# A change to a kernel

A Trainium2 kernel in Tile. Each change is traced through the code before it is run; then its result is given, and at the end why.

## The inputs

From the reference program:

~~~python
D_MODEL = 1024
BATCH = 1
SEQ = 2048
DEPTH = 1
HEAD_DIM = 64
BLOCK = 128
SWA_Q_HEADS = 8
SWA_KV_HEADS = 2
SWA_GROUP = SWA_Q_HEADS // SWA_KV_HEADS
WINDOW = 128
SWA_WIDTH = SWA_Q_HEADS * HEAD_DIM
KV_WIDTH = SWA_KV_HEADS * HEAD_DIM
LRU_WIDTH = D_MODEL // 4
LRU_BLOCKS = 8
LRU_BLOCK_W = LRU_WIDTH // LRU_BLOCKS
CONV_WIDTH = 4
LRU_C = 8.0
FOX_HEADS = 4
FOX_WIDTH = FOX_HEADS * HEAD_DIM
D_MIX = SWA_WIDTH + LRU_WIDTH + FOX_WIDTH
OFF_KA = SWA_WIDTH
OFF_VA = OFF_KA + KV_WIDTH
OFF_XB = OFF_VA + KV_WIDTH
OFF_GB = OFF_XB + LRU_WIDTH
OFF_QC = OFF_GB + LRU_WIDTH
OFF_KC = OFF_QC + FOX_WIDTH
OFF_VC = OFF_KC + FOX_WIDTH
OFF_FC = OFF_VC + FOX_WIDTH
IN_COLS = OFF_FC + FOX_HEADS
IN_SPLITS = (OFF_KA, OFF_VA, OFF_XB, OFF_GB, OFF_QC, OFF_KC, OFF_VC, OFF_FC)
N_GROUPS = 4
EXPERTS_PER_GROUP = 4
N_EXPERTS = N_GROUPS * EXPERTS_PER_GROUP
TOP_K = 2
D_EXPERT = 256
EPS = 1e-6
F32 = jnp.float32
kernel_name = 'hymba_style_hybrid_swa_rglru_fox_hmoe_adaln'
~~~

The reference program's inputs, by name, type and shape:

~~~text
x: float32 [1, 2048, 1024]
c: float32 [1, 1024]
w_mod: float32 [1, 1024, 6144]
b_mod: float32 [1, 6144]
norm_mix: float32 [1, 1024]
norm_ffn: float32 [1, 1024]
w_in: float32 [1, 1024, 2052]
w_out: float32 [1, 1024, 1024]
out_gain: float32 [1, 1024]
sinks: float32 [1, 8]
conv_w: float32 [1, 4, 256]
conv_b: float32 [1, 256]
lru_wa: float32 [1, 8, 32, 32]
lru_ba: float32 [1, 256]
lru_wx: float32 [1, 8, 32, 32]
lru_bx: float32 [1, 256]
lru_lam: float32 [1, 256]
fox_bf: float32 [1, 4]
w_router_group: float32 [1, 1024, 4]
b_router_group: float32 [1, 4]
w_router_expert: float32 [1, 1024, 16]
b_router_expert: float32 [1, 16]
w_gate: float32 [1, 16, 1024, 256]
w_up: float32 [1, 16, 1024, 256]
w_down: float32 [1, 16, 256, 1024]
norm_final: float32 [1024]
~~~

## The kernel

This version passes the check below. Parts that the changes do not touch are left out, as marked.

~~~python
import numpy as np
from contextlib import ExitStack
import concourse.bass as bass
import concourse.bacc as _bacc
import concourse.tile as _tile
from concourse import mybir as _mybir
from concourse._compat import with_exitstack
from concourse.bass_utils import run_bass_kernel_spmd as _run
F32 = _mybir.dt.float32
F32R = _mybir.dt.float32r
BF16 = _mybir.dt.bfloat16
I32 = _mybir.dt.int32
AF = _mybir.ActivationFunctionType
ALU = _mybir.AluOpType
AX = _mybir.AxisListType
PSUM = bass.MemoryType.PSUM
DRAM = bass.MemoryType.DRAM
D = 1024
S = 2048
NT = S // 128
NC = S // 512
KD = D // 128
NV = 6 * 64 + 4
NE = 16
NG = 4
NL = NE + NG
EPS = 1e-6
NEG = -1.0e30
def bview(ap, parts=128):
    return bass.AP(tensor=ap.tensor, offset=ap.offset, ap=[[0, parts]] + [list(a) for a in ap.ap][1:])
@with_exitstack
def tile_kernel(ctx, tc, A, out, dbg=None):
    nc = tc.nc
    dbg = dbg or {}
    pers = ctx.enter_context(tc.tile_pool(name="pers", bufs=1))
    dram = ctx.enter_context(tc.tile_pool(name="dram", bufs=1, space=DRAM))
    ps = ctx.enter_context(tc.tile_pool(name="ps", bufs=2, space=PSUM))
    V, G, ACT, PE, SP = nc.vector, nc.gpsimd, nc.scalar, nc.tensor, nc.sync
    def f32(ap):
        return ap.bitcast(F32)
    def mm(o, l, r, first, last):
        PE.matmul(o, l, r, start=first, stop=last)
    qa_d = dram.tile([2, 512, S], F32, name="qa_d")
    ka_d = dram.tile([2, 128, S], F32, name="ka_d")
    qc_d = dram.tile([2, 256, S], F32, name="qc_d")
    kc_d = dram.tile([2, 256, S], F32, name="kc_d")
    v_d = dram.tile([S, 768], F32, name="v_d")
    cum_d = dram.tile([4, S], F32, name="cum_d")
    y_d = dram.tile([8, 128, S], F32, name="y_d")
    mod_d = dram.tile([4, D], F32, name="mod_d")
    x1_d = dram.tile([S + 256, D], F32, name="x1_d")
    h2_d = dram.tile([S + 128, D], F32, name="h2_d")
    list_d = dram.tile([NL * S, 2], I32, name="list_d")
    jmp = pers.tile([128, 128], F32, name="jmp")
    G.iota(jmp, pattern=[[1, 128]], base=0, channel_multiplier=-1, allow_small_or_imprecise_dtypes=True)
    ident = pers.tile([128, 128], F32, name="ident")
    V.tensor_scalar(ident, jmp, 0.0, None, op0=ALU.is_equal)
    ones = pers.tile([128, 128], F32, name="ones")
    V.memset(ones, 1.0)
    rp = ctx.enter_context(tc.tile_pool(name="rp", bufs=1, reuse_waits="tile"))
    def rt(i, dt, *shape):
        return rp.tile([128] + list(shape), dt, name=f"R{i}", tag=f"R{i}")
    def bank(tag):
        return ps.tile([128, 512], F32, name=tag, tag=tag, bufs={"sc": 3, "tp": 3, "pv": 2}[tag])
    def rsqrt(pool, v, r, n, tag):
        t = pool.tile([128, n], I32, name=tag + "_t", tag=tag + "_t")
        V.tensor_scalar(t, v.bitcast(I32), 1, None, op0=ALU.logical_shift_right)
        V.tensor_scalar(r.bitcast(I32), t, -1.0, 1597463007.0, op0=ALU.mult, op1=ALU.add)
        u = pool.tile([128, n], F32, name=tag + "_u", tag=tag + "_u")
        for _ in range(3):
            V.tensor_tensor(u, r, r, op=ALU.mult)
            V.scalar_tensor_tensor(u, u, -0.5, v, op0=ALU.mult, op1=ALU.mult)
            V.scalar_tensor_tensor(r, u, 1.5, r, op0=ALU.add, op1=ALU.mult)
    def softplus_neg(pool, z, o, n, tag):
        a = pool.tile([128, n], F32, name=tag + "_a", tag=tag + "_a")
        b = pool.tile([128, n], F32, name=tag + "_b", tag=tag + "_b")
        s2 = pool.tile([128, n], F32, name=tag + "_s2", tag=tag + "_s2")
        ACT.activation(a, z, AF.Abs)
        ACT.activation(a, a, AF.Exp, scale=-1.0)
        V.tensor_scalar(b, a, 2.0, None, op0=ALU.add)
        V.reciprocal(b, b)
        V.tensor_tensor(b, a, b, op=ALU.mult)
        V.tensor_tensor(s2, b, b, op=ALU.mult)
# ... lines 84 to 86 left out
        V.scalar_tensor_tensor(a, a, 2.0, b, op0=ALU.add, op1=ALU.mult)
        V.tensor_scalar(b, z, -1.0, 0.0, op0=ALU.mult, op1=ALU.max)
        V.tensor_tensor(o, a, b, op=ALU.add)
    def split(hi, lo, src, lo_eng=None):
        ACT.activation(hi, src, AF.Copy)
        (lo_eng or V).tensor_tensor(lo, src, f32(hi), op=ALU.subtract)
    H = S // 2
    with ExitStack() as p1:
        hp = p1.enter_context(tc.tile_pool(name="hT", bufs=1, reuse_waits="tile"))
        wk = p1.enter_context(tc.tile_pool(name="wk1", bufs=2, reuse_waits="tile"))
        hT = [[[rt(c * 8 + x * 4 + i, F32R, 2, 512) for i in range(4)] for x in range(2)] for c in range(2)]
        def hhi(c, k, sl=slice(None)):
            return hT[c][0][k // 2][:, k % 2, sl]
        def hlo(c, k, sl=slice(None)):
            return hT[c][1][k // 2][:, k % 2, sl]
        wnum = [0]
        AB = hp.tile([128, 16], F32, name="AB")
        halo = hp.tile([128, 2, 3], F32, name="halo")
        hlast = hp.tile([128, 2], F32, name="hlast")
        clast = hp.tile([32, 1], F32, name="clast")
        wg = hp.tile([128, 2, 2, 128], F32, name="wg")
        sp4 = hp.tile([128, 2], F32, name="sp4")
        sp8 = hp.tile([128, 2], F32, name="sp8")
        ca = hp.tile([128, KD], F32, name="ca")
        cT = hp.tile([128, KD], F32, name="cT")
        gm = hp.tile([128, KD], F32, name="gm")
        convp = hp.tile([128, 2, 5], F32, name="convp")
        lrub = hp.tile([128, 2, 3], F32, name="lrub")
        bf = hp.tile([128, 4], F32, name="bf")
# ... lines 116 to 121 left out
        def w_load(i):
            w = wk.tile([128, KD, 128], F32, name="wraw")
            SP.dma_start(w, A["w_inT"][i])
            return w
        def w_split(w):
            o = 16 + wnum[0] % 4 * 2
            wnum[0] += 1
            hi, lo = rt(o, F32R, KD, 128), rt(o + 1, F32R, KD, 128)
            split(hi, lo, w)
            return hi, lo
        xq = {}
        def x_load(hf, c):
            xq[hf, c] = []
            for t in range(4):
                x = wk.tile([128, D], F32, name="x", bufs=4)
                r0 = hf * H + c * 512 + t * 128
                SP.dma_start(x, A["x"][r0:r0 + 128, :])
                xq[hf, c].append(x)
        def x_norm(hf, c):
            ssq = wk.tile([128, 4], F32, name="ssq")
            rs = wk.tile([128, 4], F32, name="rs")
            for t, x in enumerate(xq[hf, c]):
                sq = wk.tile([128, D], BF16, name="sq", bufs=1)
                ACT.activation(sq, x, AF.Square, accum_out=ssq[:, t:t + 1])
            V.tensor_scalar(ssq, ssq, 1.0 / D, EPS, op0=ALU.mult, op1=ALU.add)
            rsqrt(wk, ssq, rs, 4, "rq")
            for t, x in enumerate(xq[hf, c]):
                G.tensor_scalar(x, x, rs[:, t:t + 1], 1.0, op0=ALU.mult, op1=ALU.mult)
        def x_k(hf, c, k):
            p = bank("tp")
            for t, x in enumerate(xq[hf, c]):
                PE.transpose(p[:, t * 128:(t + 1) * 128], x[:, k * 128:(k + 1) * 128], ident)
            h = wk.tile([128, 512], F32, name="hraw")
            V.tensor_scalar(h, p, AB[:, 8 + k:9 + k], AB[:, k:k + 1], op0=ALU.mult, op1=ALU.add)
            split(hhi(c, k), hlo(c, k), h, G if k % 2 else V)
        ACT.activation(ca, cT, AF.Silu)
        with tc.tile_pool(name="mod", bufs=1, reuse_waits="tile") as mp:
            acc = mp.tile([128, 2 * D], F32, name="acc")
# ... lines 160 to 162 left out
            for k in range(KD):
                w = mp.tile([128, 2 * D], F32, name="wm", bufs=4)
# ... lines 165 to 177 left out
            sp = mp.tile([128, 2], F32, name="sp")
# ... lines 179 to 181 left out
        lp = p1.enter_context(tc.tile_pool(name="lru", bufs=2, reuse_waits="tile"))
        vp = p1.enter_context(tc.tile_pool(name="vf", bufs=1, reuse_waits="tile"))
# ... lines 184 to 187 left out
        def proj(wh, wl, c):
            p = bank("sc")
            for k in range(KD):
                mm(p, wh[:, k, :], hhi(c, k), k == 0, False)
                mm(p, wh[:, k, :], hlo(c, k), False, False)
                mm(p, wl[:, k, :], hhi(c, k), False, k == KD - 1)
            return p
        lt = {}
        def xb_evac(c, h, p):
            b = lp.tile([128, 515], F32, name="xb", bufs=4)
            lt["xb", c, h] = b
            V.tensor_copy(b[:, 0:3], halo[:, h, :])
            ACT.activation(b[:, 3:515], p, AF.Copy)
            V.tensor_copy(halo[:, h, :], b[:, 512:515])
        def gb_evac(c, h, p):
            b = lp.tile([128, 512], F32, name="gb", bufs=4)
            lt["gb", c, h] = b
            ACT.activation(b, p, AF.Gelu_apprx_tanh)
        def lru_a(c, h):
            xb = lt["xb", c, h]
            xc = lp.tile([128, 512], F32, name="xc")
            lt["xc", c, h] = xc
            V.tensor_scalar(xc, xb[:, 0:512], convp[:, h, 0:1], convp[:, h, 4:5], op0=ALU.mult, op1=ALU.add)
            for k in range(1, 4):
                V.scalar_tensor_tensor(xc, xb[:, k:k + 512], convp[:, h, k:k + 1], xc, op0=ALU.mult, op1=ALU.add)
        def lru_b(c, h):
            ra = lp.tile([128, 512], F32, name="ra")
            lt["ra", c, h] = ra
            for g, dst in ((0, ra), (1, lt["xb", c, h][:, 0:512])):
                p = bank("pv")
                mm(p, wg[:, h, g, :], lt["xc", c, h], True, True)
                ACT.activation(dst, p, AF.Sigmoid, bias=lrub[:, h, g:g + 1])
        def lru_c(hf, c):
            tts = [lp.tile([128, 512], F32, name="tt") for h in range(2)]
# ... lines 222 to 236 left out
        def mod_sec(sec):
            ac = wk.tile([128, D], F32, name="ac", bufs=1)
            G.memset(ac, 0.0)
            G.dma_start(ac[0:1, :], A["b_mod"][:, sec * D:(sec + 1) * D])
            for k in range(KD):
                w = wk.tile([128, D], F32, name="x", bufs=4)
                SP.dma_start(w, A["w_mod"][k * 128:(k + 1) * 128, sec * D:(sec + 1) * D])
                V.scalar_tensor_tensor(ac, w, ca[:, k:k + 1], ac, op0=ALU.mult, op1=ALU.add)
            return ac
        def mod_out(sec, ac):
            for n in range(2):
                sl = slice(n * 512, (n + 1) * 512)
                p = bank("pv")
                mm(p[0:32, :], ones[:, 0:32], ac[:, sl], True, True)
                r = wk.tile([1, 512], F32, name="hraw")
                ACT.activation(r, p[0:1, :], AF.Copy)
                if sec == 4:
                    g2 = wk.tile([1, 512], F32, name="hraw")
                    G.dma_start(g2, A["norm_ffn"][:, sl])
                    V.scalar_tensor_tensor(r, r, 1.0, g2, op0=ALU.add, op1=ALU.mult)
                G.dma_start(mod_d[sec - 2:sec - 1, sl], r)
        jobs = [(ka_d, 0, 1.0, 8)] + [(qa_d, i, 0.125, 9 + i) for i in range(4)] + \
               [(kc_d, 0, 1.0, 4), (kc_d, 1, 1.0, 5), (qc_d, 0, 0.125, 6), (qc_d, 1, 0.125, 7)]
        NJ = len(jobs)
        wvh = vp.tile([128, KD, NV], F32R, name="wvh")
        wvl = vp.tile([128, KD, NV], F32R, name="wvl")
        def wv_k(k):
            wv = vp.tile([128, NV], F32, name="wv", bufs=2)
            SP.dma_start(wv, A["w_vf"][k * 128:(k + 1) * 128, :])
            split(wvh[:, k, :], wvl[:, k, :], wv)
        for hf in range(2):
# ... lines 268 to 293 left out
            for j, (dst, ct, scl, _) in enumerate(jobs):
# ... lines 295 to 299 left out
                for c in range(2):
                    p = proj(wh, wl, c)
                    hi = wk.tile([128, 512], F32R, name="ehi")
                    lo = wk.tile([128, 512], F32R, name="elo")
# ... lines 304 to 324 left out
            fz = vp.tile([128, 8, 4], F32, name="fz")
            if hf == 0:
                wt = []
            for t in range(8):
# ... lines 329 to 336 left out
                v = wk.tile([128, 6, 2, 64], F32R, name="v")
# ... lines 338 to 351 left out
            lf = vp.tile([128, 8, 32], F32, name="lf")
            V.memset(lf, 0.0)
            lz = vp.tile([128, 32], F32, name="lz")
            softplus_neg(vp, fz.rearrange("p t h -> p (t h)"), lz, 32, "spf")
            V.tensor_copy(lf[:, :, 0:4], lz.rearrange("p (t h) -> p t h", h=4))
            zz = vp.tile([32, 4, 128], F32, name="zz")
            V.memset(zz, 1.0)
            V.memset(zz[:, :, 0:1], 0.0)
            for c in range(2):
# ... lines 361 to 363 left out
                ls = wk.tile([32, 512], F32, name="hraw")
                V.tensor_tensor_scan(ls, zz.rearrange("p t k -> p (t k)"), p[0:32, :], 0.0, op0=ALU.mult, op1=ALU.add)
                l3 = ls.rearrange("p (t k) -> p t k", k=128)
                of = vp.tile([32, 5], F32, name="of")
# ... lines 368 to 370 left out
                cs = wk.tile([32, 4, 128], F32, name="hraw")
# ... lines 372 to 374 left out
    with ExitStack() as p2:
        wk = p2.enter_context(tc.tile_pool(name="wk2", bufs=2, reuse_waits="tile"))
        cmask = wk.tile([128, 128], F32, name="cmask", bufs=1)
        V.tensor_scalar(cmask, jmp, 0.0, NEG, op0=ALU.is_gt, op1=ALU.mult)
        sink = wk.tile([128, 8], F32, name="sink", bufs=1)
        G.dma_start(sink, bview(A["sinks"]))
        SK = [[rt(i * 2 + x, F32R, 2, 384) for x in range(2)] for i in range(2)]
        SV = [rt(4 + i, F32R, 3, 256) for i in range(2)]
        bias = [rt(6 + i, F32, 4, 256) for i in range(2)]
        SQ = [[rt(8 + i * 2 + kv, F32R, 4, 256) for kv in range(2)] for i in range(2)]
        SY = [rt(12 + i, F32, 4, 256) for i in range(2)]
        ST = [rt(14 + i, F32, 4, 256) for i in range(2)] + [wk.tile([128, 4, 256], F32, name="st2", bufs=1)]
        HD = [[rt(16 + 2 * i + x, F32R, 1024) for x in range(2)] for i in range(4)] + \
             [[wk.tile([128, 1024], F32R, name=f"hd{x}", bufs=1) for x in range(2)]]
        ROW = [[wk.tile([128, n], F32, name=f"row{i}_{r}", bufs=1) for r in range(4)] for i, n in ((0, 1536), (1, 2048))]
        dist, msk, msk2 = (ST[2][:, i, :] for i in range(3))
        G.iota(dist, pattern=[[-1, 256]], base=128, channel_multiplier=1, allow_small_or_imprecise_dtypes=True)
        V.tensor_scalar(msk, dist, 0.0, NEG, op0=ALU.is_lt, op1=ALU.mult)
        V.tensor_scalar(msk2, dist, 128.0, NEG, op0=ALU.is_ge, op1=ALU.mult)
        V.tensor_tensor(msk, msk, msk2, op=ALU.add)
# ... lines 395 to 397 left out
        def pv_acc(pv, v, p, n0, first, last):
            npv[0] += 1
            if npv[0] % WHOLE == 0:
                w = wk.tile([128, 512], F32R, name="ptlo", bufs=3)
                ACT.activation(f32(w[:, n0:]), p[:, n0:], AF.Copy)
                PE.matmul(pv[:, n0:], f32(v), f32(w[:, n0:]), start=first, stop=last, skip_group_check=True)
                return
            hi = wk.tile([128, 512], F32R, name="pthi", bufs=3)
            lo = wk.tile([128, 512], F32R, name="ptlo", bufs=3)
            split(hi[:, n0:], lo[:, n0:], p[:, n0:])
            PE.matmul(pv[:, n0:], v, hi[:, n0:], start=first, stop=False, skip_group_check=True)
            PE.matmul(pv[:, n0:], v, lo[:, n0:], start=False, stop=last, skip_group_check=True)
        def swa_load(b):
            kt, vt, qt = SK[b % 2], SV[b % 2], SQ[b % 2]
            t0 = b * 256
            o = 0 if b else 128
            for x in range(2):
                for r in (0, 64):
                    SP.dma_start(f32(kt[x][r:r + 64, :, o:]),
                                 ka_d[x][:, t0 - 128 + o:t0 + 256].rearrange("(v c) t -> c v t", c=64))
                for kv in range(2):
                    SP.dma_start(f32(qt[kv][x * 64:x * 64 + 64]),
                                 qa_d[x][kv * 256:kv * 256 + 256, t0:t0 + 256].rearrange("(h c) t -> c h t", c=64))
            SP.dma_start(f32(vt[:, o // 128:, :]), v_d[t0 - 128 + o:t0 + 256, 0:256].rearrange("(t p) c -> p t c", p=128))
        def swa_unit(n, kv):
# ... lines 423 to 426 left out
            mx = wk.tile([128, 4], F32, name="mx", bufs=4)
            rs = wk.tile([128, 4], F32, name="rsum", bufs=4)
            es = wk.tile([128, 4], F32, name="es", bufs=4)
# ... lines 430 to 445 left out
            V.tensor_tensor(rs, rs, es, op=ALU.add)
            V.reciprocal(rs, rs)
            for g in range(4):
                G.tensor_scalar(t[:, g, o:], t[:, g, o:], rs[:, g:g + 1], 1.0, op0=ALU.mult, op1=ALU.mult)
# ... lines 450 to 456 left out
            tmp = wk.tile([128, 2, 128], F32, name="ytmp")
# ... lines 458 to 463 left out
        swa_next = [0, 0.0]
        def swa_step(weight=None):
            if weight is not None:
                swa_next[1] += weight * 32.0 / SWA_SPAN
            while swa_next[0] < 32 and (weight is None or swa_next[0] < swa_next[1]):
                u = swa_next[0]
                swa_next[0] += 1
                if u % 4 == 0 and u < 28:
                    swa_load(u // 4 + 1)
                swa_unit(u // 2, u % 2)
        def fox_load(h, c, i):
            q = wk.tile([128, 512], F32R, name="fq")
# ... lines 476 to 487 left out
        def fox_row(hb, i):
            c, r = i // 4, i % 4
            q = hb[c][0][:, r * 128:(r + 1) * 128]
            row = ROW[c % 2][r]
            bd = wk.tile([128, 128], F32, name="bd")
            mx = wk.tile([128, 2], F32, name="fmx", bufs=4)
# ... lines 494 to 496 left out
            for cc in range(c + 1):
                n = 512 if cc < c else (r + 1) * 128
                sc = bank("sc")
                mm(sc[:, 0:n], q, hb[cc][1][:, 0:n], True, False)
                mm(sc[:, 0:n], q, hb[cc][2][:, 0:n], False, True)
                full = n if cc < c else n - 128
                segs = [(0, full, hb[cc][4][:, 0:full])] if full else []
                if cc == c:
                    segs.append((full, 128, bd))
                for so, sn, bb in segs:
                    V.tensor_tensor_reduce(row[:, cc * 512 + so:cc * 512 + so + sn], sc[:, so:so + sn], bb, 1.0, prev,
                                           op0=ALU.add, op1=ALU.max, accum_out=mx[:, a:a + 1])
                    prev = mx[:, a:a + 1]
                    a = 1 - a
            n = (i + 1) * 128
            ng = mx[:, a:a + 1]
            V.tensor_scalar(ng, prev, -1.0, None, op0=ALU.mult)
            rs = wk.tile([128, 1], F32, name="frs", bufs=4)
            ACT.activation(row[:, 0:n], row[:, 0:n], AF.Exp, bias=ng, accum_out=rs)
            V.reciprocal(rs, rs)
            G.tensor_scalar(row[:, 0:n], row[:, 0:n], rs, 1.0, op0=ALU.mult, op1=ALU.mult)
            swa_step(0.5 * (i + 1) / 4)
            return row
        def fox_out(h, c, hb, rows):
            pv = bank("pv")
            nj = 4 * c + 4
            for j in range(nj):
                r0 = max(0, j - 4 * c)
                p = bank("tp")
                for r in range(r0, 4):
# ... lines 527 to 529 left out
            tmp = wk.tile([128, 512], F32, name="ftmp", bufs=1)
            yo = wk.tile([128, 512], F32, name="fyo", bufs=1)
# ... lines 532 to 536 left out
        SWA_SPAN = 112.0
        WHOLE = 3
        gate_m = wk.tile([128, D], F32, name="gate_m", bufs=1)
        og = wk.tile([128, 8], F32, name="og", bufs=1)
        SP.dma_start(gate_m, bview(mod_d[0:1, :]))
        SP.dma_start(og, A["out_gainT"])
        def wo_prep(k):
            raw = wk.tile([128, D], F32, name="woraw")
            SP.dma_start(raw, A["w_out"][k * 128:(k + 1) * 128, :])
            V.scalar_tensor_tensor(raw, raw, og[:, k:k + 1], gate_m, op0=ALU.mult, op1=ALU.mult)
            wo.append((rt(2 * k, F32R, D), rt(2 * k + 1, F32R, D)))
            split(*wo[k], raw, G)
        wo = []
        li = wk.tile([128, NL, 16, 2], I32, name="woraw")
        V.memset(li, 0)
        G.iota(li[:, 0:NE, :, 0], pattern=[[0, NE], [0, 16]], base=S, channel_multiplier=1)
        G.iota(li[:, NE:NL, :, 0], pattern=[[0, NG], [0, 16]], base=S + 128, channel_multiplier=1)
        zt = wk.tile([128, D], F32, name="woraw")
        V.memset(zt, 0.0)
        nf = 0
        swa_load(0)
        for h in range(4):
            hb = []
            for c in range(NC):
                hb.append(fox_load(h, c, nf % 5))
                nf += 1
                rows = [fox_row(hb, 4 * c + r) for r in range(4)]
                fox_out(h, c, hb, rows)
                if h == 0 and c == 0:
                    for e in range(NL):
                        SP.dma_start(list_d[e * S:(e + 1) * S, :].rearrange("(p j) w -> p (j w)", p=128),
                                     li[:, e].rearrange("p j w -> p (j w)"))
# ... lines 569 to 577 left out
    WR = [rt(16 + i, F32, 1024) for i in range(6)]
    def w_fetch(e):
        for k in range(KD):
            w = WR[k // 2].rearrange("p (k g c) -> p k g c", k=2, g=2)
            SP.dma_start(w[:, k % 2, 0, :], A["w_gate"][e, k * 128:(k + 1) * 128, :])
            SP.dma_start(w[:, k % 2, 1, :], A["w_up"][e, k * 128:(k + 1) * 128, :])
        for k in range(2):
            SP.dma_start(WR[4 + k], A["w_down"][e, k * 128:(k + 1) * 128, :])
    def w_splits(W):
        for k in range(KD):
            w = WR[k // 2].rearrange("p (k c) -> p k c", k=2)
            split(W[0][k // 2][:, k % 2, :], W[1][k // 2][:, k % 2, :], w[:, k % 2, :], G if k % 2 else V)
        for k in range(2):
            split(W[2][k], W[3][k], WR[4 + k])
    with ExitStack() as p3:
        cn = p3.enter_context(tc.tile_pool(name="p3c", bufs=1, reuse_waits="tile"))
        wk = p3.enter_context(tc.tile_pool(name="p3w", bufs=2, reuse_waits="tile"))
        A2, B2 = rt(22, F32, D), rt(23, F32, D)
        for t, i in ((B2, 1), (A2, 2)):
            SP.dma_start(t, bview(mod_d[i:i + 1, :]))
        wr = cn.tile([128, KD, 20], F32, name="wr")
        SP.dma_start(wr, A["w_rtT"])
        br = cn.tile([128, 20], F32, name="br")
        SP.dma_start(br, bview(A["b_rt"]))
        iom = cn.tile([128, 4], F32, name="iom")
        G.iota(iom, pattern=[[1, 4]], base=-4, channel_multiplier=0, allow_small_or_imprecise_dtypes=True)
        ebase = cn.tile([128, NL], F32, name="ebase")
        G.iota(ebase, pattern=[[S, NL]], base=0, channel_multiplier=0, allow_small_or_imprecise_dtypes=True)
        vals = cn.tile([128, NT, 3, 2], I32, name="vals")
        V.memset(vals, 0)
        G.iota(vals[:, :, :, 0], pattern=[[128, NT], [0, 3]], base=0, channel_multiplier=1)
        before = cn.tile([128, 128], F32, name="before")
        V.tensor_scalar(before, jmp, 0.0, None, op0=ALU.is_gt)
        cumM = cn.tile([128, NL], F32, name="cumM")
        V.memset(cumM, 0.0)
        inv = cn.tile([128, 3], F32, name="inv")
        V.memset(inv[:, 0:1], 1.0 / 512)
        V.memset(inv[:, 1:3], 1.0 / 256)
        GRP = ((0, 4), (4, 6), (6, 8))
        CH = (4, 4, 4, 3, 1)
# ... lines 618 to 620 left out
        def stats(t0, n):
            pst = bank("tp")
            for i in range(n):
                t = t0 + i
                r0 = t * 128
                yt = wk.tile([128, 8, 128], F32, name="yr", bufs=3)
                SP.dma_start(yt, y_d[:, :, r0:r0 + 128].rearrange("c p t -> p c t"))
                yh = wk.tile([128, 8, 128], F32R, name="yh", bufs=4)
                yl = wk.tile([128, 8, 128], F32R, name="yl", bufs=4)
                yhl[t] = yh, yl
                split(yh, yl, yt, G)
                sq = wk.tile([128, 8, 128], F32, name="sq3", bufs=1)
                ACT.activation(sq, yt, AF.Square)
                sg = wk.tile([128, 4, 128], F32, name="sg", bufs=1)
# ... lines 635 to 637 left out
                for g, a in enumerate((0, 2, 3)):
                    mm(pst[:, i * 3 + g:i * 3 + g + 1], sg[:, a, :], ones[:, 0:1], True, True)
            v3 = wk.tile([128, n, 3], F32, name=f"v3_{n}")
            V.tensor_tensor(v3, pst[:, 0:n * 3].rearrange("p (t g) -> p t g", g=3),
                            inv.unsqueeze(1).to_broadcast([128, n, 3]), op=ALU.mult)
            V.tensor_scalar(v3, v3, EPS, None, op0=ALU.add)
            r3 = wk.tile([128, n * 3], F32, name=f"r3_{n}")
            rsqrt(wk, v3.rearrange("p t g -> p (t g)"), r3, n * 3, f"rq3_{n}")
            for i in range(n):
                r3s[t0 + i] = r3[:, i * 3:i * 3 + 3]
        def out_proj(t):
            r0 = t * 128
            x = wk.tile([128, D], F32, name="x3")
            SP.dma_start(x, A["x"][r0:r0 + 128, :])
            x1 = wk.tile([128, D], F32, name="x1", bufs=5)
            x1s[t] = x1
            yh, yl = yhl.pop(t)
            src = x
            for g, (a, b) in enumerate(GRP):
                for n in range(2):
                    sl = slice(n * 512, (n + 1) * 512)
                    p = bank("sc")
                    for k in range(a, b):
                        mm(p, yh[:, k, :], wo[k][0][:, sl], k == a, False)
                        mm(p, yh[:, k, :], wo[k][1][:, sl], False, False)
                        mm(p, yl[:, k, :], wo[k][0][:, sl], False, k == b - 1)
                    V.scalar_tensor_tensor(x1[:, sl], p, r3s[t][:, g:g + 1], src[:, sl], op0=ALU.mult, op1=ALU.add)
                src = x1
            SP.dma_start(x1_d[r0:r0 + 128, :], x1)
        def router(t0, n):
            def small(m, name):
                return wk.tile([128, 4, m], F32, name=name, tag="r_" + name)[:, 0:n, :]
            def bc(ap, m):
                return ap.to_broadcast([128, n, m])
            ss = small(1, "ss").rearrange("p t o -> p (t o)")
            rs = small(1, "rs").rearrange("p t o -> p (t o)")
            for i in range(n):
                junk = wk.tile([128, D], F32, name="sq3", bufs=1)
                ACT.activation(junk, x1s[t0 + i], AF.Square, accum_out=ss[:, i:i + 1])
            V.tensor_scalar(ss, ss, 1.0 / D, EPS, op0=ALU.mult, op1=ALU.add)
            rsqrt(wk, ss, rs, n, f"rq1_{n}")
            pl = bank("pv")
            for i in range(n):
                r0 = (t0 + i) * 128
                h2 = wk.tile([128, D], F32, name="h2")
                V.scalar_tensor_tensor(h2, x1s.pop(t0 + i), rs[:, i:i + 1], A2, op0=ALU.mult, op1=ALU.mult)
                V.tensor_tensor(h2, h2, B2, op=ALU.add)
                SP.dma_start(h2_d[r0:r0 + 128, :], h2)
                hT = wk.tile([128, KD, 128], F32, name="hT3")
                for hf in range(2):
                    p = bank("tp")
                    for k in range(4):
                        PE.transpose(p[:, k * 128:(k + 1) * 128], h2[:, (hf * 4 + k) * 128:(hf * 4 + k + 1) * 128], ident)
                    ACT.activation(hT[:, hf * 4:hf * 4 + 4, :], p, AF.Copy)
                for k in range(KD):
                    mm(pl[:, i * 20:i * 20 + 20], hT[:, k, :], wr[:, k, :], k == 0, k == KD - 1)
            def first_max(p, m, oh):
                c, j = small(4, "fc"), small(1, "fj")
                V.tensor_tensor(c, p, bc(m, 4), op=ALU.is_ge)
                V.tensor_tensor(c, c, bc(iom.unsqueeze(1), 4), op=ALU.mult)
                V.tensor_reduce(j, c, axis=AX.X, op=ALU.min)
                V.tensor_tensor(oh, bc(iom.unsqueeze(1), 4), bc(j, 4), op=ALU.is_equal)
            def softmax4(src, dst, m):
                ng, sm = small(1, "sn"), small(1, "sm")
                V.tensor_reduce(ng, src, axis=AX.X, op=ALU.max)
                V.tensor_tensor(dst, src, bc(ng, 4), op=ALU.subtract)
                ACT.activation(dst, dst, AF.Exp)
                V.tensor_reduce(sm, dst, axis=AX.X, op=ALU.add)
                V.reciprocal(sm, sm)
                V.tensor_tensor(dst, dst, bc(sm, 4), op=ALU.mult)
                V.tensor_reduce(m, dst, axis=AX.X, op=ALU.max)
            lg = small(20, "lg")
            V.tensor_tensor(lg, pl[:, 0:n * 20].rearrange("p (t e) -> p t e", e=20), bc(br.unsqueeze(1), 20), op=ALU.add)
            pg, gm_ = small(4, "pg"), small(1, "gm")
            softmax4(lg[:, :, 0:4], pg, gm_)
            Ms = small(NL, "Ms")
            ohg = Ms[:, :, 16:20]
            first_max(pg, gm_, ohg)
            sel = small(16, "sel").rearrange("p t (l g) -> p t l g", g=4)
            ine = small(4, "ine")
            for i in range(n):
                V.tensor_tensor(sel[:, i], lg[:, i, 4:20].rearrange("p (g l) -> p l g", g=4),
                                ohg[:, i:i + 1, :].to_broadcast([128, 4, 4]), op=ALU.mult)
            V.tensor_reduce(ine, sel, axis=AX.X, op=ALU.add)
            pe = small(4, "pe")
            m2 = small(2, "m2")
            softmax4(ine, pe, m2[:, :, 0:1])
            oh = [small(4, "oh0"), small(4, "oh1")]
            first_max(pe, m2[:, :, 0:1], oh[0])
            V.scalar_tensor_tensor(pe, oh[0], -2.0, pe, op0=ALU.mult, op1=ALU.add)
            V.tensor_reduce(m2[:, :, 1:2], pe, axis=AX.X, op=ALU.max)
            first_max(pe, m2[:, :, 1:2], oh[1])
            sw = small(1, "sw")
            V.tensor_tensor(sw, m2[:, :, 0:1], m2[:, :, 1:2], op=ALU.add)
            V.reciprocal(sw, sw)
            V.tensor_tensor(sw, sw, gm_, op=ALU.mult)
            V.tensor_tensor(vals[:, t0:t0 + n, 0:2, 1].bitcast(F32), m2, bc(sw, 2), op=ALU.mult)
            M = [small(16, "M0"), small(16, "M1")]
            for s in range(2):
                for i in range(n):
                    V.tensor_tensor(M[s][:, i, :].rearrange("p (g l) -> p g l", g=4),
                                    ohg[:, i, :].unsqueeze(2).to_broadcast([128, 4, 4]),
                                    oh[s][:, i:i + 1, :].to_broadcast([128, 4, 4]), op=ALU.mult)
            V.tensor_tensor(Ms[:, :, 0:16], M[0], M[1], op=ALU.add)
            cp = small(NL, "cp")
            V.tensor_copy(cp[:, 0, :], cumM)
            for i in range(1, n):
                V.tensor_tensor(cp[:, i, :], cp[:, i - 1, :], Ms[:, i - 1, :], op=ALU.add)
            V.tensor_tensor(cumM, cp[:, n - 1, :], Ms[:, n - 1, :], op=ALU.add)
            pr = bank("pv")
            mm(pr[:, 0:n * NL], before, Ms.rearrange("p t e -> p (t e)"), True, False)
            mm(pr[:, 0:n * NL], ones, cp.rearrange("p t e -> p (t e)"), False, True)
            pos = small(NL, "pos")
            V.tensor_tensor(pos, pr[:, 0:n * NL].rearrange("p (t e) -> p t e", e=NL), bc(ebase.unsqueeze(1), NL), op=ALU.add)
            df = small(3, "df")
            jk = small(16, "jk")
            for s in range(2):
                V.tensor_tensor(jk, M[s], pos[:, :, 0:16], op=ALU.mult)
                V.tensor_reduce(df[:, :, s:s + 1], jk, axis=AX.X, op=ALU.add)
            V.tensor_tensor(jk[:, :, 0:4], ohg, pos[:, :, 16:20], op=ALU.mult)
            V.tensor_reduce(df[:, :, 2:3], jk[:, :, 0:4], axis=AX.X, op=ALU.add)
            di = wk.tile([128, 3, n * 3], I32, name=f"di{n}")
            V.tensor_copy(di[:, 0, :], df.rearrange("p t s -> p (t s)"))
            V.tensor_scalar(di[:, 1, :], di[:, 0, :], 127, 4, op0=ALU.bitwise_and, op1=ALU.logical_shift_left)
            V.tensor_scalar(di[:, 2, :], di[:, 0, :], 7, 15, op0=ALU.logical_shift_right, op1=ALU.bitwise_and)
            V.tensor_tensor(di[:, 1, :], di[:, 1, :], di[:, 2, :], op=ALU.bitwise_or)
            V.tensor_scalar(di[:, 0, :], di[:, 0, :], 11, 11, op0=ALU.logical_shift_right, op1=ALU.logical_shift_left)
            V.tensor_tensor(di[:, 0, :], di[:, 0, :], di[:, 1, :], op=ALU.bitwise_or)
            for i in range(n):
                for s in range(3):
                    d = G.indirect_dma_start(out=list_d[:, :],
                                             out_offset=bass.IndirectOffsetOnAxis(ap=di[:, 0, i * 3 + s:i * 3 + s + 1], axis=0),
                                             in_=vals[:, t0 + i, s, :], in_offset=None)
                    tc.declare_no_dep(d.ins, group="places", reason="each place is written once")
                    tc.add_to_no_dep_group("places", d.ins)
                    placed.append(d.ins)
        starts = [sum(CH[:i]) for i in range(len(CH))]
        stats(0, CH[0])
        w_fetch(0)
        for c, n in enumerate(CH):
            for i in range(n):
                out_proj(starts[c] + i)
                if i == 0 and c + 1 < len(CH):
                    stats(starts[c + 1], CH[c + 1])
            router(starts[c], n)
        W0 = [[rt(i * 4 + j, F32R, 2, 512) for j in range(4)] for i in range(2)] + \
             [[rt(8 + i * 2 + j, F32R, D) for j in range(2)] for i in range(2)]
        w_splits(W0)
        pc = bank("pv")
        mm(pc[:, 0:NL], ones, cumM, True, True)
        ci = pers.tile([1, NL], I32, name="ci")
        V.tensor_copy(ci, pc[0:1, 0:NL])
        for e in range(NL):
            nreg.append(nc.values_load(ci[0:1, e:e + 1], min_val=0, max_val=S))
    with ExitStack() as p4:
        wp = p4.enter_context(tc.tile_pool(name="p4w", bufs=2, reuse_waits="tile"))
        wk = p4.enter_context(tc.tile_pool(name="p4k", bufs=1, reuse_waits="tile"))
        yp = p4.enter_context(tc.tile_pool(name="p4y", bufs=2, reuse_waits="tile"))
        xh = [wk.tile([128, KD, 128], F32R, name=f"xh{i}") for i in range(3)]
        xl = [wk.tile([128, KD, 128], F32R, name=f"xl{i}") for i in range(3)]
        xg = [wk.tile([128, D], F32, name=f"xg{i}") for i in range(5)]
        for b in xg:
            V.memset(b, 0.0)
        LT = [wk.tile([128, NT, 2], I32, name=f"LT{i}") for i in range(4)]
        X5 = [wk.tile([128, D], F32, name=f"X5{i}") for i in range(4)]
        LG = wk.tile([128, NT, 2], I32, name="LG")
        PI = [wk.tile([128, 1], I32, name=f"PI{i}") for i in range(2)]
        hid = wk.tile([128, 256], F32, name="hid")
        hh = wk.tile([128, 2, 128], F32R, name="hh")
        hl = wk.tile([128, 2, 128], F32R, name="hl")
        W = [W0, [[wk.tile([128, 2, 512], F32R, name=f"w1{i}{j}") for j in range(4)] for i in range(2)] +
# ... lines 809 to 813 left out
        def list_load(dst, e):
            i = SP.dma_start(dst.rearrange("p j w -> p (j w)"), list_d[e * S:(e + 1) * S, :].rearrange("(p j) w -> p (j w)", p=128))
            if len(lists) < 3:
                for d in placed:
                    tc.add_manual_dep(i.ins, d.name, _mybir.DependencyInfo(
                        _mybir.DependencyClass.Sync, _mybir.DependencyReason.DATA), reason="all places written")
            lists.append(e)
        def gather(dst, idx):
            G.indirect_dma_start(out=dst, out_offset=None, in_=h2_d[:, :],
                                 in_offset=bass.IndirectOffsetOnAxis(ap=idx, axis=0), bounds_check=S - 1, oob_is_err=False)
        def x_T(src, i):
            for hf in range(2):
                p = bank("tp")
                for k in range(4):
                    PE.transpose(p[:, k * 128:(k + 1) * 128], src[:, (hf * 4 + k) * 128:(hf * 4 + k + 1) * 128], ident)
                sl = slice(hf * 4, hf * 4 + 4)
                split(xh[i][:, sl, :], xl[i][:, sl, :], p.rearrange("p (k t) -> p k t", k=4))
        def down(w, idx, g):
            yo = yp.tile([128, D], F32, name="yo")
            for n in range(2):
# ... lines 834 to 839 left out
                V.tensor_tensor(yo[:, sl], pd, gate_f[:, sl], op=ALU.mult)
            i = G.indirect_dma_start(out=x1_d[:, :], out_offset=bass.IndirectOffsetOnAxis(ap=idx, axis=0),
                                     in_=yo, in_offset=None, compute_op=ALU.add)
            if g:
                tc.declare_no_dep(i.ins, group=f"fin{g - 1}", reason="tokens of another group")
            tc.add_to_no_dep_group(f"add{g}", i.ins)
            last_add[g] = i.ins
        def body(e, t):
# ... lines 848 to 850 left out
            if t == 0:
                if e + 2 < NE:
                    gather(xg[3 + e % 2], LT[(e + 2) % 4][:, 0, 0:1])
                if e + 3 < NE:
                    list_load(LT[(e + 3) % 4], e + 3)
            if t + 2 < NT:
                gather(xg[1 + t % 2], lt[:, t + 2, 0:1])
            xi = 0 if t == 0 else 1 + t % 2
            pg = bank("pv")
            for k in range(KD):
                wh, wl = w[0][k // 2][:, k % 2, :], w[1][k // 2][:, k % 2, :]
                mm(pg, xh[xi][:, k, :], wh, k == 0, False)
                mm(pg, xh[xi][:, k, :], wl, False, False)
                mm(pg, xl[xi][:, k, :], wh, False, k == KD - 1)
            ACT.activation(hid, pg[:, 0:256], AF.Silu)
            V.scalar_tensor_tensor(hid, hid, lt[:, t, 1:2].bitcast(F32), pg[:, 256:512], op0=ALU.mult, op1=ALU.mult)
            if t + 1 < NT:
                x_T(xg[0] if t == 0 else xg[1 + (t - 1) % 2], 1 + (t + 1) % 2)
            if more:
                gather(xg[0], LT[(e + 1) % 4][:, 1, 0:1])
                x_T(xg[3 + (e + 1) % 2], 0)
            if t:
                down(w, lt[:, t - 1, 0:1], e // 4)
# ... lines 874 to 884 left out
            if t == 0:
# ... lines 886 to 888 left out
                if e >= 4:
                    g = e // 4 - 1
                    if e % 4 == 0:
                        list_load(LG, NE + g)
                    else:
                        for u in range(2 * (e % 4) - 2, 2 * (e % 4)):
                            pend.append((g, fin_get(g, u, X5[u % 4]), u))
        def chain(e, t):
            if t < NT:
                with tc.If(nreg[e] > t * 128):
                    body(e, t)
                    chain(e, t + 1)
        def fin_get(g, t, x):
            i = G.indirect_dma_start(out=x, out_offset=None, in_=x1_d[:, :],
                                     in_offset=bass.IndirectOffsetOnAxis(ap=LG[:, t, 0:1], axis=0))
            if g + 1 < NG:
                tc.declare_no_dep(i.ins, group=f"add{g + 1}", reason="tokens of another group")
                tc.add_manual_dep(i.ins, last_add[g].name, _mybir.DependencyInfo(
                    _mybir.DependencyClass.Sync, _mybir.DependencyReason.DATA), reason="the group's last sum")
            tc.add_to_no_dep_group(f"fin{g}", i.ins)
            return x
        def fin(g, t, x):
            ss = yp.tile([128, 1], F32, name="ss5")
            junk = yp.tile([128, D], BF16, name="junk5", bufs=1)
            ACT.activation(junk, x, AF.Square, accum_out=ss)
            V.tensor_scalar(ss, ss, 1.0 / D, EPS, op0=ALU.mult, op1=ALU.add)
            rs = yp.tile([128, 1], F32, name="rs5")
            rsqrt(yp, ss, rs, 1, "rq5")
            V.scalar_tensor_tensor(x, x, rs, nf, op0=ALU.mult, op1=ALU.mult)
            G.indirect_dma_start(out=out, out_offset=bass.IndirectOffsetOnAxis(ap=LG[:, t, 0:1], axis=0),
                                 in_=x, in_offset=None, bounds_check=S - 1, oob_is_err=False)
        def fin_chain(g, t):
            if t < NT:
                with tc.If(nreg[NE + g] > t * 128):
                    fin(g, t, fin_get(g, t, X5[t % 4]))
                    fin_chain(g, t + 1)
# ... lines 925 to 928 left out
        SP.dma_start(nf, bview(A["norm_final"]))
        gather(xg[3], LT[0][:, 0, 0:1])
        gather(xg[0], LT[0][:, 1, 0:1])
        gather(xg[4], LT[1][:, 0, 0:1])
        x_T(xg[3], 0)
        w_fetch(1)
        for e in range(NE):
# ... lines 936 to 940 left out
        for g, x, u in pend:
            fin(g, u, x)
        list_load(LG, NL - 1)
        for u in range(4):
            fin(NG - 1, u, fin_get(NG - 1, u, X5[u]))
        fin_chain(NG - 1, 4)
    def dump(name, ap):
        if name in dbg:
            SP.dma_start(dbg[name], ap)
    for nm, t in (("qa", qa_d), ("ka", ka_d), ("qc", qc_d), ("kc", kc_d), ("v", v_d), ("cum", cum_d), ("mod", mod_d)):
        dump(nm, t[tuple(slice(None) for _ in t.shape)])
    dump("yb", y_d[4:6])
    dump("ya", y_d[0:4])
# ... lines 954 to 986 left out
def kernel(**inputs):
    arrays = _layout(inputs)
    nc = _bacc.Bacc("TRN2", target_bir_lowering=False, num_devices=1)
    aps = {k: nc.dram_tensor("in_" + k, v.shape, _mybir.dt.from_np(v.dtype), kind="ExternalInput").ap()
           for k, v in arrays.items()}
    out = nc.dram_tensor("out_0_dram", (S, D), F32, kind="ExternalOutput").ap()
    with _tile.TileContext(nc) as tc:
        tile_kernel(tc, aps, out)
    r = _run(nc, [{"in_" + k: v for k, v in arrays.items()}], core_ids=[0])
    return np.asarray(r.results[0]["out_0_dram"]).reshape(1, S, D)
~~~

## The check

Each version is built for the chip and then run in the instruction-level simulator with its race detector on. The run must end, and the outputs must be finite and agree with the reference within bounds. A version can fail by a data race, a semaphore race, a deadlock, NaN or inf, wrong values, a read of memory that it has not written, or a refusal by the build. The simulator fills memory that was never written with NaN and refuses most reads of bytes that still belong to an earlier tile. Tile gives a tile its slot at its first write; tiles of one tag take their slots in the order in which the code first writes them, while other ready work may be reordered; a deadlock over slots is found when the kernel is built. The race detector takes semaphore waits and drains, with what follows from them, as order. Queue order serves between TensorE's matmuls and transposes, except in the row-tile case below; on another engine it does not order a compute instruction's write after an earlier compute instruction's read, whatever the distance. It also counts as data races, when nothing orders them, two engines on one PSUM bank and 32-partition quadrant, reads included; two matmuls from different row tiles of one tiling mode into one bank and quadrant; and two Pool instructions in which different Q7 cores both read or both write the same 16 partitions, the cores being counted from each operand's start partition. A wait on an engine's compute instruction covers its earlier compute instructions. Most reads of SBUF or PSUM bytes last written under another tensor's name are refused, padding included.

## Change 1, to the kernel above

~~~diff
--- before.py
+++ after.py
@@ -599,8 +599,14 @@
         SP.dma_start(wr, A["w_rtT"])
         br = cn.tile([128, 20], F32, name="br")
         SP.dma_start(br, bview(A["b_rt"]))
-        iom = cn.tile([128, 4], F32, name="iom")
-        G.iota(iom, pattern=[[1, 4]], base=-4, channel_multiplier=0, allow_small_or_imprecise_dtypes=True)
+        io4 = cn.tile([128, 4], F32, name="io4")
+        G.iota(io4, pattern=[[1, 4]], base=-4, channel_multiplier=0, allow_small_or_imprecise_dtypes=True)
+        io16 = cn.tile([128, 16], F32, name="io16")
+        G.iota(io16, pattern=[[1, 16]], base=-16, channel_multiplier=0, allow_small_or_imprecise_dtypes=True)
+        MM = [cn.tile([128, 4, 3, NL], F32, name=f"MM{i}") for i in range(2)]
+        for t in MM:
+            V.memset(t, 0.0)
+        batches = []
         ebase = cn.tile([128, NL], F32, name="ebase")
         G.iota(ebase, pattern=[[S, NL]], base=0, channel_multiplier=0, allow_small_or_imprecise_dtypes=True)
         vals = cn.tile([128, NT, 3, 2], I32, name="vals")
@@ -614,7 +620,7 @@
         V.memset(inv[:, 0:1], 1.0 / 512)
         V.memset(inv[:, 1:3], 1.0 / 256)
         GRP = ((0, 4), (4, 6), (6, 8))
-        CH = (4, 4, 4, 3, 1)
+        CH = (4, 4, 3, 2, 2, 1)
         yhl = {}
         r3s = {}
         x1s = {}
@@ -681,7 +687,7 @@
                 r0 = (t0 + i) * 128
                 h2 = wk.tile([128, D], F32, name="h2")
                 V.scalar_tensor_tensor(h2, x1s.pop(t0 + i), rs[:, i:i + 1], A2, op0=ALU.mult, op1=ALU.mult)
-                V.tensor_tensor(h2, h2, B2, op=ALU.add)
+                (V if t0 + n == NT else G).tensor_tensor(h2, h2, B2, op=ALU.add)
                 SP.dma_start(h2_d[r0:r0 + 128, :], h2)
                 hT = wk.tile([128, KD, 128], F32, name="hT3")
                 for hf in range(2):
@@ -691,55 +697,32 @@
                     ACT.activation(hT[:, hf * 4:hf * 4 + 4, :], p, AF.Copy)
                 for k in range(KD):
                     mm(pl[:, i * 20:i * 20 + 20], hT[:, k, :], wr[:, k, :], k == 0, k == KD - 1)
-            def first_max(p, m, oh):
-                c, j = small(4, "fc"), small(1, "fj")
-                V.tensor_tensor(c, p, bc(m, 4), op=ALU.is_ge)
-                V.tensor_tensor(c, c, bc(iom.unsqueeze(1), 4), op=ALU.mult)
+            def first_max(p, m, io, oh, w):
+                c, j = small(w, "fc"), small(1, "fj")
+                V.tensor_tensor(c, p, bc(m, w), op=ALU.is_ge)
+                V.tensor_tensor(c, c, bc(io.unsqueeze(1), w), op=ALU.mult)
                 V.tensor_reduce(j, c, axis=AX.X, op=ALU.min)
-                V.tensor_tensor(oh, bc(iom.unsqueeze(1), 4), bc(j, 4), op=ALU.is_equal)
-            def softmax4(src, dst, m):
-                ng, sm = small(1, "sn"), small(1, "sm")
-                V.tensor_reduce(ng, src, axis=AX.X, op=ALU.max)
-                V.tensor_tensor(dst, src, bc(ng, 4), op=ALU.subtract)
-                ACT.activation(dst, dst, AF.Exp)
-                V.tensor_reduce(sm, dst, axis=AX.X, op=ALU.add)
-                V.reciprocal(sm, sm)
-                V.tensor_tensor(dst, dst, bc(sm, 4), op=ALU.mult)
-                V.tensor_reduce(m, dst, axis=AX.X, op=ALU.max)
+                V.tensor_tensor(oh, bc(io.unsqueeze(1), w), bc(j, w), op=ALU.is_equal)
             lg = small(20, "lg")
             V.tensor_tensor(lg, pl[:, 0:n * 20].rearrange("p (t e) -> p t e", e=20), bc(br.unsqueeze(1), 20), op=ALU.add)
-            pg, gm_ = small(4, "pg"), small(1, "gm")
-            softmax4(lg[:, :, 0:4], pg, gm_)
-            Ms = small(NL, "Ms")
-            ohg = Ms[:, :, 16:20]
-            first_max(pg, gm_, ohg)
-            sel = small(16, "sel").rearrange("p t (l g) -> p t l g", g=4)
-            ine = small(4, "ine")
-            for i in range(n):
-                V.tensor_tensor(sel[:, i], lg[:, i, 4:20].rearrange("p (g l) -> p l g", g=4),
-                                ohg[:, i:i + 1, :].to_broadcast([128, 4, 4]), op=ALU.mult)
-            V.tensor_reduce(ine, sel, axis=AX.X, op=ALU.add)
-            pe = small(4, "pe")
-            m2 = small(2, "m2")
-            softmax4(ine, pe, m2[:, :, 0:1])
-            oh = [small(4, "oh0"), small(4, "oh1")]
-            first_max(pe, m2[:, :, 0:1], oh[0])
-            V.scalar_tensor_tensor(pe, oh[0], -2.0, pe, op0=ALU.mult, op1=ALU.add)
-            V.tensor_reduce(m2[:, :, 1:2], pe, axis=AX.X, op=ALU.max)
-            first_max(pe, m2[:, :, 1:2], oh[1])
-            sw = small(1, "sw")
-            V.tensor_tensor(sw, m2[:, :, 0:1], m2[:, :, 1:2], op=ALU.add)
-            V.reciprocal(sw, sw)
-            V.tensor_tensor(sw, sw, gm_, op=ALU.mult)
-            V.tensor_tensor(vals[:, t0:t0 + n, 0:2, 1].bitcast(F32), m2, bc(sw, 2), op=ALU.mult)
-            M = [small(16, "M0"), small(16, "M1")]
-            for s in range(2):
-                for i in range(n):
-                    V.tensor_tensor(M[s][:, i, :].rearrange("p (g l) -> p g l", g=4),
-                                    ohg[:, i, :].unsqueeze(2).to_broadcast([128, 4, 4]),
-                                    oh[s][:, i:i + 1, :].to_broadcast([128, 4, 4]), op=ALU.mult)
-            V.tensor_tensor(Ms[:, :, 0:16], M[0], M[1], op=ALU.add)
-            cp = small(NL, "cp")
+            M = MM[len(batches) % 2][:, 0:n]
+            batches.append(t0)
+            m = small(3, "m")
+            ohg = M[:, :, 2, 16:20]
+            V.tensor_reduce(m[:, :, 0:1], lg[:, :, 0:4], axis=AX.X, op=ALU.max)
+            first_max(lg[:, :, 0:4], m[:, :, 0:1], io4, ohg, 4)
+            pen = small(4, "pen")
+            V.tensor_scalar(pen, ohg, -NEG, NEG, op0=ALU.mult, op1=ALU.add)
+            em, em2 = small(16, "em"), small(16, "em2")
+            V.tensor_tensor(em.rearrange("p t (g l) -> p t g l", g=4), lg[:, :, 4:20].rearrange("p t (g l) -> p t g l", g=4),
+                            pen.unsqueeze(3).to_broadcast([128, n, 4, 4]), op=ALU.add)
+            V.tensor_reduce(m[:, :, 1:2], em, axis=AX.X, op=ALU.max)
+            first_max(em, m[:, :, 1:2], io16, M[:, :, 0, 0:16], 16)
+            V.scalar_tensor_tensor(em2, M[:, :, 0, 0:16], NEG, em, op0=ALU.mult, op1=ALU.add)
+            V.tensor_reduce(m[:, :, 2:3], em2, axis=AX.X, op=ALU.max)
+            first_max(em2, m[:, :, 2:3], io16, M[:, :, 1, 0:16], 16)
+            Ms, cp = small(NL, "Ms"), small(NL, "cp")
+            V.tensor_reduce(Ms, M.rearrange("p t s e -> p t e s"), axis=AX.X, op=ALU.add)
             V.tensor_copy(cp[:, 0, :], cumM)
             for i in range(1, n):
                 V.tensor_tensor(cp[:, i, :], cp[:, i - 1, :], Ms[:, i - 1, :], op=ALU.add)
@@ -747,26 +730,36 @@
             pr = bank("pv")
             mm(pr[:, 0:n * NL], before, Ms.rearrange("p t e -> p (t e)"), True, False)
             mm(pr[:, 0:n * NL], ones, cp.rearrange("p t e -> p (t e)"), False, True)
-            pos = small(NL, "pos")
-            V.tensor_tensor(pos, pr[:, 0:n * NL].rearrange("p (t e) -> p t e", e=NL), bc(ebase.unsqueeze(1), NL), op=ALU.add)
+            pr = pr[:, 0:n * NL].rearrange("p (t e) -> p t e", e=NL)
+            fl, row = small(NL, "fl"), small(NL, "row")
+            V.tensor_scalar(fl, pr, -63.5, 1.0 / 128, op0=ALU.add, op1=ALU.mult)
+            V.scalar_tensor_tensor(row, pr, 16.0, bc(ebase.unsqueeze(1), NL), op0=ALU.mult, op1=ALU.add)
+            V.tensor_scalar(fl, fl, 8388608.0, 8388608.0, op0=ALU.add, op1=ALU.subtract)
+            V.scalar_tensor_tensor(row, fl, -2047.0, row, op0=ALU.mult, op1=ALU.add)
+            jk = wk.tile([128, 4, 3, NL], F32, name="jk")[:, 0:n]
+            V.tensor_tensor(jk, M, row.unsqueeze(2).to_broadcast([128, n, 3, NL]), op=ALU.mult)
             df = small(3, "df")
-            jk = small(16, "jk")
-            for s in range(2):
-                V.tensor_tensor(jk, M[s], pos[:, :, 0:16], op=ALU.mult)
-                V.tensor_reduce(df[:, :, s:s + 1], jk, axis=AX.X, op=ALU.add)
-            V.tensor_tensor(jk[:, :, 0:4], ohg, pos[:, :, 16:20], op=ALU.mult)
-            V.tensor_reduce(df[:, :, 2:3], jk[:, :, 0:4], axis=AX.X, op=ALU.add)
-            di = wk.tile([128, 3, n * 3], I32, name=f"di{n}")
-            V.tensor_copy(di[:, 0, :], df.rearrange("p t s -> p (t s)"))
-            V.tensor_scalar(di[:, 1, :], di[:, 0, :], 127, 4, op0=ALU.bitwise_and, op1=ALU.logical_shift_left)
-            V.tensor_scalar(di[:, 2, :], di[:, 0, :], 7, 15, op0=ALU.logical_shift_right, op1=ALU.bitwise_and)
-            V.tensor_tensor(di[:, 1, :], di[:, 1, :], di[:, 2, :], op=ALU.bitwise_or)
-            V.tensor_scalar(di[:, 0, :], di[:, 0, :], 11, 11, op0=ALU.logical_shift_right, op1=ALU.logical_shift_left)
-            V.tensor_tensor(di[:, 0, :], di[:, 0, :], di[:, 1, :], op=ALU.bitwise_or)
+            V.tensor_reduce(df, jk, axis=AX.X, op=ALU.add)
+            di = wk.tile([128, 4, 3], I32, name="di")[:, 0:n]
+            V.tensor_copy(di, df)
+            ex, sm, pp, sw = small(21, "ex"), small(2, "sm"), small(2, "pp"), small(1, "sw")
+            V.tensor_tensor(ex[:, :, 0:4], lg[:, :, 0:4], bc(m[:, :, 0:1], 4), op=ALU.subtract)
+            V.tensor_tensor(ex[:, :, 4:20], em, bc(m[:, :, 1:2], 16), op=ALU.subtract)
+            V.tensor_tensor(ex[:, :, 20:21], m[:, :, 2:3], m[:, :, 1:2], op=ALU.subtract)
+            ACT.activation(ex, ex, AF.Exp)
+            V.tensor_reduce(sm[:, :, 0:1], ex[:, :, 0:4], axis=AX.X, op=ALU.add)
+            V.tensor_reduce(sm[:, :, 1:2], ex[:, :, 4:20], axis=AX.X, op=ALU.add)
+            V.reciprocal(sm, sm)
+            V.tensor_copy(pp[:, :, 0:1], sm[:, :, 1:2])
+            V.tensor_tensor(pp[:, :, 1:2], ex[:, :, 20:21], sm[:, :, 1:2], op=ALU.mult)
+            V.tensor_tensor(sw, pp[:, :, 0:1], pp[:, :, 1:2], op=ALU.add)
+            V.reciprocal(sw, sw)
+            V.tensor_tensor(sw, sw, sm[:, :, 0:1], op=ALU.mult)
+            V.tensor_tensor(vals[:, t0:t0 + n, 0:2, 1].bitcast(F32), pp, bc(sw, 2), op=ALU.mult)
             for i in range(n):
                 for s in range(3):
                     d = G.indirect_dma_start(out=list_d[:, :],
-                                             out_offset=bass.IndirectOffsetOnAxis(ap=di[:, 0, i * 3 + s:i * 3 + s + 1], axis=0),
+                                             out_offset=bass.IndirectOffsetOnAxis(ap=di[:, i, s:s + 1], axis=0),
                                              in_=vals[:, t0 + i, s, :], in_offset=None)
                     tc.declare_no_dep(d.ins, group="places", reason="each place is written once")
                     tc.add_to_no_dep_group("places", d.ins)
@@ -796,8 +789,8 @@
         xh = [wk.tile([128, KD, 128], F32R, name=f"xh{i}") for i in range(3)]
         xl = [wk.tile([128, KD, 128], F32R, name=f"xl{i}") for i in range(3)]
         xg = [wk.tile([128, D], F32, name=f"xg{i}") for i in range(5)]
-        for b in xg:
-            V.memset(b, 0.0)
+        for i in (3, 0, 4, 1, 2):
+            V.memset(xg[i], 0.0)
         LT = [wk.tile([128, NT, 2], I32, name=f"LT{i}") for i in range(4)]
         X5 = [wk.tile([128, D], F32, name=f"X5{i}") for i in range(4)]
         LG = wk.tile([128, NT, 2], I32, name="LG")
~~~

### Trace

1. Hunks in order.
   - Constants: `iom` becomes `io4` and `io16`. Two zeroed tiles `MM[0..1]` of [128,4,3,20] are added, and `batches`.
   - `CH` becomes (4,4,3,2,2,1), which still sums to 16.
   - The `B2` add of `h2` goes to Pool except in the last batch.
   - Routing is rewritten. `softmax4`, `sel`, `M0`, `M1`, `pe` and `oh` go; `m`, `pen`, `em`, `em2` and the wider `first_max` come.
   - Place arithmetic moves from int bit operations to float: `fl`, `row`, `jk`, `df`, `di`.
   - The weights are computed after the places, through `ex`, `sm`, `pp` and `sw`.
   - The scatter offset becomes `di[:, i, s:s + 1]`.
   - The `xg` memsets are reordered.

2. Batches. The starts are 0, 4, 8, 11, 13, 15. In `small`, `[:, 0:n, :]` of a four-row tile is contiguous, so `Ms.rearrange("p t e -> p (t e)")` is n*20 wide, at most 80. `pl` likewise uses at most 80 columns of its bank. The tags `v3_{n}` and `rq1_{n}` now have a variant for n = 2; growth is small. Lookahead `stats(starts[c + 1], CH[c + 1])` adds at most four `yh` entries while bufs is 4. At c = 0, i = 0 the first tile's entry has already been popped by `out_proj(0)`, as before. Smaller batches do not raise the count.

3. Pool add: `(V if t0 + n == NT else G).tensor_tensor(h2, h2, B2, op=ALU.add)`. All operands are SBUF, so the PSUM ban on GpSimd is not touched. The operands start at partition 0, so each core keeps its own 16 partitions. VectorE writes `h2`, Pool rewrites it, and SP and TensorE read it; those are cross-engine dependencies over a named tile, which Tile tracks. The step is legal.

4. Is `MM` read before it is written? `V.memset(t, 0.0)` fills both tiles. A batch rewrites only `M[:, :, 0, 0:16]`, `M[:, :, 1, 0:16]` and `M[:, :, 2, 16:20]`. The remaining cells stay zero for every n, because no other line writes them. Batch 2 reuses `MM[0]` and rewrites the rows it takes.

5. Selection. `io4` runs -4..-1. `first_max` multiplies the is_ge mask by it, takes the minimum, and compares for equality, giving the first maximum. `pen` is 0 for the chosen group and -1e30 elsewhere. `em` keeps the chosen four logits. With `io16` from -16 to -1 the one-hot lands on g*4+l, as before. `em2` lowers the winner to about -1e30, so the next maximum is the second in the group. The tag `r_fc` now holds widths 4 and 16, and its slot is sized to the larger. Each `fc` is dead after its `first_max`. This part holds.

6. Counts. `M.rearrange("p t s e -> p t e s")` reduced on X sums three slots into [128,n,20]. That equals the former `Ms`, since slots 0 and 1 never share an expert and slot 2 owns columns 16..19. `cumM` continues from `cp`. The two matmuls into `pr` form one group, first start then stop, as before. So `pr` is the exact integer place `pos` in each list.

7. Target of the place formula. The old bits give `e*2048 + (pos & 127)*16 + (pos >> 7)`. With q = floor(pos/128), the new form is `16*pos - 2047*q + e*2048`. For pos = 130, q = 1: 2080 - 2047 = 33, and 2*16+1 = 33. The algebra agrees, provided `fl` is q.

8. Is `fl` really q? The lines are `V.tensor_scalar(fl, pr, -63.5, 1.0 / 128, op0=ALU.add, op1=ALU.mult)` and `V.tensor_scalar(fl, fl, 8388608.0, 8388608.0, op0=ALU.add, op1=ALU.subtract)`. The Trainium skill (VectorE page) states fp32 compute internally.
   - pos = 200: 136.5/128 = 1.066. Above 2^23 the fp32 spacing is 1, so the sum is 8388609 and `fl` = 1. Right.
   - pos = 100: 0.285 gives 8388608 and `fl` = 0. Right.
   - pos = 0: -0.496. The sum is 8388607.504, below 2^23, where the fp32 spacing is 0.5. The nearest value is 8388607.5, so `fl` = -0.5.
   - pos = 31: -0.254 also goes to 8388607.5. pos = 32: -0.246 goes to 8388608 and `fl` = 0.
   
   So places 0..31 of every list get `fl` = -0.5. Carrying the intermediate wider would not help, as -0.496 would then stay unrounded.

9. Effect. `row` gains 1023.5: for e = 0, pos = 0 it is 1023.5, where 0 is meant. `df` passes that sum through a single nonzero `M` entry, and `V.tensor_copy(di, df)` turns it into 1023 or 1024. Rounded to 1024+16*pos, it is the cell of place pos+64. Truncated, it is 1023+16*pos, a cell in column 15, which belongs to a place of 1920 or more. Both stay within `list_d`, so nothing is out of bounds there. Cells 16*pos for pos 0..31 keep the prefill, `base=S` for experts and `base=S + 128` for groups.

10. Follow the lists. `nreg` still holds the full counts from `cumM`. In the group lists, rows for places 0..31 hold S+128+p. The last-stage scatter uses `LG[:, t, 0:1]` with `bounds_check=S - 1, oob_is_err=False`, so dummy indices are dropped. A displaced token either sits in column 15, which an ordinary count never reaches, or contends with place pos+64 for one cell, and one of the two is lost. Either way about 32 tokens per group are never written to `out` by `fin`. The printed `fin` is the visible writer of `out`. An output row that no instruction writes keeps the simulator's NaN fill.

11. Could a race be met sooner? In the rounded case two scatters to `list_d` hit one cell, and `declare_no_dep(d.ins, group="places", ...)` removes the ordering between them. That needs the conversion to round up, a list with 65 or more places, and a detector that compares runtime addresses under that declaration. It is possible but not certain. The expert gathers also skip rows, which leaves finite errors in tokens that are written.

12. Weights. `ex` has columns 0:4, 4:20 and 20:21 all written before `Exp`. Masked entries become exp(-1e30) = 0. `sm` holds both reciprocals. `pp` is 1/sum and exp(m2-m1)/sum, matching the old pair of probabilities, and `sw` normalises by the group probability. `vals` is written before the scatters that read it. This agrees with the earlier values.

13. Remaining hunk: the `xg` memset order (3, 0, 4, 1, 2) covers all five tiles, each before its gather.

14. Weighing: the rounding constant fails for every list's first 32 places on every schedule. The expected consequence is output rows left unwritten, hence NaN. A write collision in `list_d` is the possible rival, and plain wrong values follow if the output buffer starts finite. The forecast is failure by NaN in the output.

Verdict before the run: it produces NaN or inf (chance of passing: 4 in 100).

### Result

The version failed with a data race.

~~~text
RaceCondition: Single-core race (core 0)
WRITE(list_d_73) without proper synchronization with prior op WRITE(list_d_73) that updates DMASW3_49 to 96, but this WRITE only waited on DMASW3_49 >= 80. Both are SDMA packets (numbered per (queue, engine) ring, over the whole run, in the order their producers registered them): prior is packet #43 on SWDGE queue 0 (qPoolDynamic) engine 6; current is packet #46 on SWDGE queue 0 (qPoolDynamic) engine 15: different SDMA engines of one queue, and nothing but a waited semaphore orders packets across engines. Remedy: wait the earlier DMA's semaphore before issuing the later one, or keep every pack [cut]
Prior Instruction I-8978 :  PL DMACopy wait:S[DVE_49]>=1412 out=[dt.int32@list_d_73_set:[[2, 40960], [1, 2]]] in=[dt.int32@vals_8349_set:[[96, 128], [1, 2]], dt.int32@di_8957_set:[[12, 128], [1, 1]], R[Pool_last_index_8976]] queue=qPoolDynamic mode=Copy oob_is_err=True cce_op=AluOpType.bypass single_packet=False ant_dge_precooked=False  update:S[DMASW3_49]+=16
Current Instruction I-8987 :  PL DMACopy out=[dt.int32@list_d_73_set:[[2, 40960], [1, 2]]] in=[dt.int32@vals_8349_set+6:[[96, 128], [1, 2]], dt.int32@di_8957_set+3:[[12, 128], [1, 1]], R[Pool_last_index_8985]] queue=qPoolDynamic mode=Copy oob_is_err=True cce_op=AluOpType.bypass single_packet=False ant_dge_precooked=False  update:S[DMASW6_49]+=16
~~~

## Trying a fix

Steps 8, 9 and 11 found it. I-8978 (DMASW3_49) scatters token tile 0, slot 0; I-8987 (`vals` +6, `di` +3) tile 1, slot 0; packets #43 and #46 write one `list_d` cell unordered. The Remedy text is cut. The repair must supply whole-number rounding below zero too.

~~~diff
--- before.py
+++ after.py
@@ -735,5 +735,5 @@
             V.tensor_scalar(fl, pr, -63.5, 1.0 / 128, op0=ALU.add, op1=ALU.mult)
             V.scalar_tensor_tensor(row, pr, 16.0, bc(ebase.unsqueeze(1), NL), op0=ALU.mult, op1=ALU.add)
-            V.tensor_scalar(fl, fl, 8388608.0, 8388608.0, op0=ALU.add, op1=ALU.subtract)
+            V.tensor_scalar(fl, fl, 12582912.0, 12582912.0, op0=ALU.add, op1=ALU.subtract)
             V.scalar_tensor_tensor(row, fl, -2047.0, row, op0=ALU.mult, op1=ALU.add)
             jk = wk.tile([128, 4, 3, NL], F32, name="jk")[:, 0:n]
~~~

At 12582912 the fp32 spacing is 1 on both sides, so -0.496 rounds to 0, 0.496 to 0 and 0.504 to 1; no place gives a tie. Every cell is then distinct and `df` whole. Shapes, slots and instruction counts stay. The risk is an intermediate kept wider than fp32, which the late first collision argues against, or a fault in the later, unreached stages. Passing is likely. Chance of passing: 88 in 100.

The patched version passed the check.

The patched version passed, which confirms that the rounding constant was the fault in this run; it was not run on a chip. The patch cures it: places become whole and distinct, so the scatters may stay unordered. It adds no order and gives up no part of the change. The printed code shows no other place with this rounding. The `CH` split, the Pool add and the new weights passed together, so none is proven alone.

## Why change 1 failed

The rule that decides the case is the message's: nothing but a waited semaphore orders packets across engines. The DMA page of the Trainium skill says the same of the 16 DMA engines. `declare_no_dep(d.ins, group="places", ...)` leaves the scatters unordered. Before the change they were safe because the bit operations gave every place its own cell. A chip would be harmed too: with either integer conversion tokens go to wrong cells.

The trace in hindsight. Step 11 named the very collision, then called it "possible but not certain", and step 14 ranked it below NaN.

One stated condition, a list with 65 or more places, was never counted. 2048 tokens over 4 groups put at least 512 in some group, and 4096 choices over 16 experts at least 256 in some expert. Runtime addresses were implied too: every scatter names all of `list_d`, so whole-tensor comparison would have flagged the original kernel's scatters. The rounding direction stayed open; 1023.5 + 16p goes to the even 1024 + 16p under round-to-nearest-even, which fits the reported collision.

The scatters also run in `router`, before any output is written, so a collision is met before the NaN of step 10. No run reached that NaN. The patched version lacks its cause, since its places are right.

To carry over. When computed offsets feed scatters declared free of dependence, check the arithmetic at the smallest and largest values, and wherever a rounding step crosses a change of the fp32 spacing, as at 2^23 here. A repeated offset in two scatters that nothing orders is a race at the scatter, met before any later effect of the wrong data.
